# A change to a kernel

A Trainium2 kernel in raw Bass. Each change is traced through the code before it is run; then its result is given, and at the end why.

## The inputs

From the reference program:

~~~python
D_MODEL = 1024
BATCH = 1
SEQ = 256
DEPTH = 2
CHUNK = 64
Q_BLOCK = 128
EPS = 1e-6
NEG_INF = -1e30
GM_WIDTH = 512
GM_GROUPS = 4
GM_CH = GM_WIDTH // GM_GROUPS
GM_SPAN = 128
MLA_HEADS = 4
MLA_Q_RANK = 256
MLA_KV_RANK = 128
MLA_NOPE = 128
MLA_ROPE = 64
MLA_V = 128
ROPE_THETA = 10000.0
DIFF_HEADS = 4
DIFF_HEAD = 64
DIFF_V = 2 * DIFF_HEAD
REL_BUCKETS = 32
REL_MAX_DIST = 128
N_BRANCH = 3
BRANCH_WIDTH = 512
FFN_DENSE = 2816
N_EXPERTS = 8
TOP_K = 2
FFN_EXPERT = 3584
N_DENSE = (DEPTH + 1) // 2
N_MOE = DEPTH // 2
A_COLS = 2 * GM_WIDTH
C_Q_COLS = DIFF_HEADS * 2 * DIFF_HEAD
C_K_COLS = DIFF_HEADS * 2 * DIFF_HEAD
C_V_COLS = DIFF_HEADS * DIFF_V
IN_SIZES = (A_COLS, MLA_Q_RANK, MLA_KV_RANK, MLA_ROPE, C_Q_COLS, C_K_COLS, C_V_COLS)
IN_SPLITS = tuple(int(v) for v in np.cumsum(IN_SIZES)[:-1])
IN_WIDTH = int(sum(IN_SIZES))
kernel_name = 'hybrid_gmlp_mla_diffattn_moe_encoder'
~~~

The reference program's inputs, by name, type and shape:

~~~text
x: float32 [1, 256, 1024]
g_mix: float32 [2, 1024]
w_in: float32 [2, 1024, 3008]
gm_ln_g: float32 [2, 512]
gm_ln_b: float32 [2, 512]
gm_w_s: float32 [2, 4, 128, 128]
gm_b_s: float32 [2, 4, 128]
mla_g_cq: float32 [2, 256]
mla_g_ckv: float32 [2, 128]
mla_w_uq: float32 [2, 256, 768]
mla_w_ukv: float32 [2, 128, 1024]
diff_lq1: float32 [2, 64]
diff_lk1: float32 [2, 64]
diff_lq2: float32 [2, 64]
diff_lk2: float32 [2, 64]
diff_g_sub: float32 [2, 128]
rel_bias: float32 [32, 4]
w_gate: float32 [2, 3, 1024, 1024]
b_gate: float32 [2, 3, 1024]
w_branch: float32 [2, 3, 512, 1024]
w_o: float32 [2, 1024, 1024]
g_ffn: float32 [2, 1024]
ffn_w1: float32 [1, 1024, 2816]
ffn_w3: float32 [1, 1024, 2816]
ffn_w2: float32 [1, 2816, 1024]
moe_router: float32 [1, 1024, 8]
moe_w1: float32 [1, 8, 1024, 3584]
moe_w3: float32 [1, 8, 1024, 3584]
moe_w2: float32 [1, 8, 3584, 1024]
g_final: float32 [1024]
~~~

## The kernel

This version passes the check below. Parts that the changes do not touch are left out, as marked.

~~~python
import math
from contextlib import ExitStack
import concourse.bass as bass
from concourse import mybir
F32 = mybir.dt.float32
F32R = mybir.dt.float32r
I32 = mybir.dt.int32
ALU = mybir.AluOpType
ACT = mybir.ActivationFunctionType
AX = mybir.AxisListType
P = 128
TOKENS, D, DEPTH = 256, 1024, 2
NB = TOKENS // P
KD = D // P
# ... lines 15 to 20 left out
HD = 64
QC = NOPE + ROPE
CW = QR + KVR + ROPE
FD, FE, NE = 2816, 3584, 8
# ... lines 25 to 28 left out
SLOT = P
EXTRA = 2 * TOKENS // (SLOT + 1)
SLOTS = NE + EXTRA
# ... lines 32 to 40 left out
ORDER = [(p, m, q) for p, m in ((0, 0), (0, 1), (1, 0), (1, 1), (0, 2), (2, 0), (2, 1), (1, 2), (3, 0), (3, 1), (2, 2), (3, 2))
         for q in range(pair_units(p))]
UNITS = len(ORDER)
assert UNITS == 42 and pair_width(PAIRS - 1) == 512
def unit_end(p, m):
    return max(n for n, (p2, m2, _) in enumerate(ORDER) if (p2, m2) == (p, m))
TURNS = [10, 10, 19, 19, 31, 31, 37]
TAKEN = [14, 14, 23, 23, 35, 35, 40]
GATHERED = 31
# ... lines 50 to 56 stand in the diff
U0, V0 = 0, GM
C0 = 2 * GM
DQ0 = C0 + CW
DK0 = DQ0 + 2 * HEADS * HD
DV0 = DK0 + 2 * HEADS * HD
R_MIX = 0
R_FFN = R_MIX + DEPTH * KD
R_BG = R_FFN + DEPTH * KD
R_CQ = R_BG + DEPTH * 3 * KD
R_CKV = R_CQ + DEPTH * 2
# ... lines 67 to 72 stand in the diff
T_LOW = T_IOTA + SLOT
T_THR = T_LOW + NE * NE
T_EID = T_THR + NM
# ... lines 76 to 83 left out
G_BRS = [11, 12, 14, 15, 16, 17]
G_O = 18
# ... lines 86 to 91 left out
def group_units(g):
    if g >= G_O:
        return [MIX_UNITS - 4 + g - G_O, MIX_UNITS - 2 + g - G_O]
    first = sum(1 if i in G_BRS else 2 for i in range(g))
# ... lines 96 to 107 left out
USES = (
# ... lines 109 to 112 left out
def nth_use(key):
    at = [k for k, _ in USES].index(key)
    bank = USES[at][1]
# ... lines 116 to 118 left out
def encoder(nc, ins, out):
    ctx = ExitStack()
    with ctx:
        arena_bytes = 212480
        base = -(-nc.sbuf_base // 512) * 512
        ctx.enter_context(nc.sbuf_tensor("arena", [P, arena_bytes // 4], F32))
        def at(name, offset, shape, dtype=F32):
            size = 4
            for n in shape[1:]:
                size *= n
            assert offset + size <= arena_bytes, name
            return nc.alloc_sbuf_tensor_at(name, shape, dtype, offset=base + offset)
        place = [0]
        def keep(name, shape, dtype=F32):
            size = 4
            for n in shape[1:]:
                size *= n
            t = at(name, place[0], shape, dtype)
            place[0] += -(-size // 32) * 32
            return t
        X = keep("X", [P, NB, D])
        over_xn = place[0]
        xn = keep("xn", [P, NB, D])
# ... lines 142 to 147 stand in the diff
        tab = keep("tab", [P, T_W])
        pcol = keep("pcol", [P, ROWS])
        bgh = keep("bgh", [P, DEPTH * 3 * KD])
# ... lines 151 to 154 left out
        nss = keep("nss", [P, 5, 2, NB])
        eps = keep("eps", [P, 1])
        warm = keep("warm", [P, 5])
        nvar = keep("nvar", [P, 5, NB])
        nsd = keep("nsd", [P, 5, NB])
        nrs = keep("nrs", [P, 5, NB])
        st = keep("st", [P, 18, 8])
        rt = keep("rt", [P, KD, NE])
# ... lines 163 to 229 left out
        ehi = [w(f"ehi{i}", 8192 * i, [P, 2048], F32R) for i in range(EHI_WORK)]
# ... lines 231 to 236 left out
        eraw = [w(f"eraw{i}", a, [P, 2048]) for i, a in enumerate(at_unit)]
        elo = [w(f"elo{i}", a, [P, 2048], F32R) for i, a in enumerate(at_unit)]
        o += 8192 * (E_GATES + E_MERGED)
        hehi = w("hehi", o, [P, KD, SLOT], F32R)
        helo = w("helo", o + 4096, [P, KD, SLOT], F32R)
        Gm = w("Gm", o + 8192, [P, NB, SLOT])
        Gg = w("Gg", o + 9216, [P, NB, SLOT])
        GT = w("GT", o + 10240, [SLOT, NB, P])
        o += 11264
        ysb = at("ysb", over_h + 8192, [SLOT, D])
        hid = at("hid", over_h + 12288, [SLOT, PAIR])
        eahi = at("eahi", over_mask, [P, 8, SLOT], F32R)
        xs = xn[:, 0, :]
# ... lines 250 to 258 stand in the diff
        rank = keep("rank", [P, NB, NE])
        sel = keep("sel", [P, NB, NE])
        ex = keep("ex", [P, NB, NE])
        lmax = keep("lmax", [P, NB])
# ... lines 263 to 265 left out
        qS = keep("qS", [P, NB, SLOTS + 1])
# ... lines 267 to 290 left out
        big = [ctx.enter_context(nc.psum_tensor(f"big{i}", [P, 2, 512], F32)) for i in range(2)]
        small = ctx.enter_context(nc.psum_tensor("small", [P, 4, 512], F32))
        def sem(name):
            return ctx.enter_context(nc.semaphore(name))
# ... lines 295 to 303 left out
        unit_done = sem("unit_done")
        pair_free = [sem(f"pair_free{i}") for i in range(2)]
# ... lines 306 to 313 left out
        x_ready = sem("x_ready")
        ss_ready = sem("ss_ready")
        var_ready = sem("var_ready")
        sd_ready = sem("sd_ready")
        rs_ready = sem("rs_ready")
        eps_ready = sem("eps_ready")
        xn_ready = [sem(f"xn_ready{b}") for b in range(NB)]
        xg_ready = sem("xg_ready")
        norm_turned = sem("norm_turned")
# ... lines 323 to 355 left out
        fhi_ready = sem("fhi_ready")
        flo_ready = sem("flo_ready")
# ... lines 358 to 368 stand in the diff
        sel_ready = sem("sel_ready")
        pos_done = sem("pos_done")
        routed = sem("routed")
        eraw_in = [sem(f"eraw_in{i}") for i in range(RING)]
        ehi_ready = sem("ehi_ready")
        elo_ready = sem("elo_ready")
# ... lines 375 to 387 left out
        gather_done = sem("gather_done")
        he_ready = sem("he_ready")
# ... lines 390 to 394 left out
        hehi_ready = sem("hehi_ready")
# ... lines 396 to 441 left out
        NU = len(units)
# ... lines 443 to 449 left out
        def turn_tiles(t):
            p, half = divmod(t, 2)
            part = slice(4 * half, 4 * half + 4)
# ... lines 453 to 473 left out
        def _(sp):
            for b in range(NB):
                sp.dma_start(X[:, b, :], ins["x"][0, b * P:(b + 1) * P, :]).then_inc(x_in, 16)
# ... lines 477 to 479 left out
            for u in range(NU):
                src, kt, cols = units[u]
                if u >= RAW:
                    sp.wait_ge(unit_done, u - RAW + 1)
# ... lines 484 to 494 left out
            def load_expert(s, e, first=False):
                for n in range(UNITS):
                    if not first or n >= RING:
                        sp.wait_ge(eunit_done, UNITS * s + (n - RING + 1))
# ... lines 499 to 502 left out
                    elif n == E_GATES + E_MERGED:
                        sp.wait_ge(unit_done, NU)
                    sp.dma_start(unit_view(eraw[n % RING], n), expert_unit(e, n)).then_inc(eraw_in[n % RING], 16)
# ... lines 506 to 515 left out
        def _(pool):
# ... lines 517 to 529 left out
            pool.dma_start(rt[:, :, :], ins["moe_router"][0].rearrange("(k p) e -> p k e", p=P)).then_inc(router_in, 16)
# ... lines 531 to 536 left out
            for b, (c, keys) in enumerate(((0, P), (P, TOKENS))):
                src = bass.AP(skew, TOKENS - 1 - b * P, [[skew_row - 1, P], [width, HEADS], [1, keys]])
                pool.dma_start(bmask[:, :, c:c + keys], src).then_inc(bias_in, 16)
            pool.wait_ge(x_ready, 4)
            pool.memset(zeros[:, :], 0.0).then_inc(zero_ready, 1)
            pool.wait_ge(zero_ready, 1)
            for s in range(SLOTS + 1):
                pool.dma_start(xs_all[SLOT * s:SLOT * s + SLOT, :], zeros[:, :]).then_inc(zeroed, 16)
            for s in range(NE - 1, SLOTS):
                done = y_out if s == NE - 1 else zeroed
                pool.dma_start(y_all[SLOT * s:SLOT * s + SLOT, :], zeros[:, :]).then_inc(done, 16)
            pool.wait_ge(x_ready, 8)
            middle_weights(1)
            pool.wait_ge(mlo_ready, 2 * DEPTH)
# ... lines 551 to 562 stand in the diff
                    pool.indirect_dma_start(xs_all[:, :], bass.IndirectOffsetOnAxis(ap=rowi[:, c, b:b + 1], axis=0),
                                            xn[:, b, :], None).then_inc(scattered, 16)
            pool.wait_ge(scattered, 16 * 2 * NB)
            pool.wait_ge(gather_done, 2)
            def slot_in(s):
                pool.dma_start(xs, xs_all[bass.ds(SLOT * s, SLOT), :]).then_inc(xs_in, 16)
            slot_in(1)
            pool.tensor_tensor(mark[:, :], eps[:, :], eps[:, :], ALU.add).then_inc(marked, 1)
            pool.wait_ge(routed, 1)
            last = pool.value_load(metai[0:1, EXTRA:EXTRA + 1], min_val=NE - 1, max_val=SLOTS - 1)
            with pool.Fori(1, last + 1) as s:
                pool.wait_ge(marked, 2 * s - 1)
                pool.wait_ge(he_ready, 2 * s + 2)
                pool.tensor_tensor(mark[:, :], eps[:, :], eps[:, :], ALU.add).then_inc(marked, 1)
# ... lines 577 to 579 left out
                pool.tensor_tensor(mark[:, :], eps[:, :], eps[:, :], ALU.add).then_inc(marked, 1)
                pool.dma_start(y_all[bass.ds(SLOT * (s - 1), SLOT), :], ysb[:, :]).then_inc(y_out, 16)
            pool.wait_ge(marked, 2 * last + 1)
            pool.wait_ge(y_out, 16 * (last + 1))
            pool.tensor_tensor(mark[:, :], eps[:, :], eps[:, :], ALU.add).then_inc(marked, 1)
            for i in range(2 * NB):
# ... lines 586 to 588 left out
                pool.indirect_dma_start(ysb[:, :], None, y_all[:, :],
                                        bass.IndirectOffsetOnAxis(ap=rowi[:, c, b:b + 1], axis=0)).then_inc(early_in, 16)
                pool.wait_ge(early_in, 16 * (i + 1))
                pool.tensor_scalar(ysb[:, :], ysb[:, :], gch[:, c, b:b + 1], None, ALU.mult).then_inc(early_scaled, 1)
                pool.wait_ge(early_scaled, i + 1)
                pool.tensor_tensor(X[:, b, :], X[:, b, :], ysb[:, :], ALU.add).then_inc(early_added, 1)
        FIRST_LOADS = 2 + 4
        MIX_LOADS = 5
        BLOCK_COLS = ((0, P), (P, TOKENS))
        def gather_place(s, i):
            return small[:, 3 - i, :] if isinstance(s, int) and s == 0 else big[i][:, 1, :]
        def flat2(ap):
            return ap.rearrange("p a n -> p (a n)")
        @block.scalar
        def _(act):
            split = [0]
            def split_to(n):
                while split[0] <= min(n, NU - 1):
# ... lines 607 to 609 left out
                    if u >= HI:
                        act.wait_ge(unit_done, u - HI + 1)
                    act.activation(whi[u % HI][:, 0:kt, 0:cols], raw[u % RAW][:, 0:kt, 0:cols],
                                   ACT.Copy).then_inc(hi_ready, 1)
                    split[0] += 1
            def norm_stats(n, ready=None, count=0):
                act.activation(warm[:, n:n + 1], eps[:, :], ACT.Sqrt)
                for half in range(2):
                    for b in range(NB):
# ... lines 619 to 622 left out
                        part = slice(512 * half, 512 * half + 512)
                        i = act.activation(xn[:, b, part], X[:, b, part], ACT.Square,
                                           accum_out=nss[:, n, half, b:b + 1])
                i.then_inc(ss_ready, 1)
                act.wait_ge(var_ready, n + 1)
                act.activation(nsd[:, n, :], nvar[:, n, :], ACT.Sqrt, scale=1.0 / D, bias=eps[:, :]).then_inc(sd_ready, 1)
            def norm(n, gain, ready=None, count=0):
                norm_stats(n, ready, count)
                act.wait_ge(rs_ready, n + 1)
                act.activation(xn[:, 1, :], X[:, 1, :], ACT.Copy, scale=nrs[:, n, 1:2]).then_inc(xn_ready[1], 1)
                if n == 0:
                    split_to(0)
                    act.wait_ge(pcol_ready, 1)
                for k in range(KD):
                    q, j = k // 2, k % 2
                    act.wait_ge(norm_turned, 4 * n + q + 1)
                    act.activation(hhi[:, k, :], big[q // 2][:, q % 2, 256 * j:256 * j + 256], ACT.Copy,
                                   scale=pcol[:, gain + k:gain + k + 1]).then_inc(norm_hi, 1)
            def copy_small(l, use, dst, cols=512):
                bank, n = nth_use((l, use))
                act.wait_ge(filled[bank], n)
                act.activation(dst, small[:, bank, 0:cols], ACT.Copy).then_inc(freed[bank], 1)
            def round_small(l, use, dst, ready, scale=1.0):
                bank, n = nth_use((l, use))
                act.wait_ge(filled[bank], n)
                act.activation(dst, small[:, bank, :], ACT.Copy, scale=scale).then_inc(ready, 1)
            def gate(l, i):
                n, half = divmod(i, 2)
                g = G_GATES[i]
                act.wait_ge(unit_done, group_end(l, g))
# ... lines 653 to 658 left out
            def mixer(l):
# ... lines 660 to 665 left out
                act.wait_ge(unit_done, group_end(l, G_DQ))
                act.activation(flat2(qdT[:, :, :]), flat2(big[0][:, :, :]), ACT.Copy).then_inc(qd_ready, 1)
                split_to(u0 + 8)
                act.wait_ge(unit_done, group_end(l, G_C))
                act.activation(csb[:, :, :], big[0][:, :, 0:CW], ACT.Copy).then_inc(c_ready, 1)
                if l == 0:
                    act.wait_ge(dots_ready, 1)
                    act.activation(edots[:, :, :], dots[:, :, :], ACT.Exp).then_inc(edots_ready, 1)
                split_to(u0 + 10)
                act.wait_ge(cvar_ready, l + 1)
                act.activation(st[:, 2, 0:4], st[:, 1, 0:4], ACT.Sqrt).then_inc(csd_ready, 1)
                split_to(u0 + 12)
                act.wait_ge(unit_done, group_end(l, G_V))
                for b in range(NB):
                    i = act.activation(vsb[:, b, :], big[0][:, b, :], ACT.Gelu_apprx_tanh,
                                       accum_out=st[:, 0, b:b + 1])
                i.then_inc(gelu_v, 1)
                split_to(u0 + 14)
                act.wait_ge(unit_done, group_end(l, G_U))
                act.activation(usb[:, :, :], big[1][:, :, :], ACT.Gelu_apprx_tanh).then_inc(gelu_u, 1)
# ... lines 686 to 692 left out
                act.activation(st[:, 0, 6:8], st[:, 0, 2:4], ACT.Sqrt).then_inc(vsd, 1)
                split_to(u0 + 16)
                for j in range(2):
                    act.wait_ge(dmax_ready, 2 * l + j + 1)
                    for i in range(4 * j, 4 * j + 4):
                        for b, (c, keys) in enumerate(BLOCK_COLS):
                            n = 2 * (i % 4) + b
                            e = act.activation(sd[:, i, c:c + keys], sd[:, i, c:c + keys], ACT.Exp,
                                               bias=st[:, 10 + j, n:n + 1], accum_out=st[:, 8 + j, n:n + 1])
# ... lines 702 to 714 left out
                for h in range(HEADS):
                    for b, (c, keys) in enumerate(BLOCK_COLS):
                        n = 2 * h + b
                        e = act.activation(sm[:, h, c:c + keys], sm[:, h, c:c + keys], ACT.Exp,
                                           bias=st[:, 12, n:n + 1], accum_out=st[:, 13, n:n + 1])
# ... lines 720 to 743 left out
                act.activation(st[:, 6, :], st[:, 5, :], ACT.Sqrt).then_inc(odsd, 1)
# ... lines 745 to 753 left out
                for half in range(2):
                    split_to(u0 + 30 + half)
                    act.wait_ge(merged_ready, 4 * l + 3 + half)
                    part = slice(4 * half, 4 * half + 4)
                    act.activation(hhi[:, part, :], merged[:, part, :], ACT.Copy, scale=0.5).then_inc(mhi_ready, 1)
                split_to(u0 + MIX_UNITS)
            def dense():
                norm(1, R_FFN, x_ready, 0)
                for f in range(FSTEPS):
# ... lines 763 to 766 left out
                    act.wait_ge(unit_done, b + 2)
                    act.activation(flat2(fsil[:, 0:nt, :]), flat2(big[0][:, :, :])[:, 0:n], ACT.Silu).then_inc(fsil_ready, 1)
                    split_to(b + 6)
                    act.wait_ge(fh_ready, f + 1)
                    act.activation(fhi[f % 2][:, 0:nt, :], fh[:, 0:nt, :], ACT.Copy).then_inc(fhi_ready, 1)
                split_to(LAYER0_UNITS)
            act.wait_ge(eps_ready, 1)
# ... lines 774 to 782 stand in the diff
                    act.wait_ge(eunit_done, UNITS * s + hi_before(n))
                act.activation(ehi[HI_OF[n]][:, :], eraw[n % RING][:, :], ACT.Copy).then_inc(ehi_ready, 1)
            def gathered(s, i):
                act.wait_ge(gather_done, 2 * s + i + 1)
                act.activation(flat2(hehi[:, 4 * i:4 * i + 4, :]), gather_place(s, i),
                               ACT.Copy).then_inc(hehi_ready, 1)
            def outputs(s, first=False):
                act.wait_ge(eunit_done, UNITS * s + UNITS)
                act.activation(ysb[:, :], flat2(small[0:SLOT, 0:2, :]), ACT.Copy).then_inc(y_ready, 1)
            def turned(s, t):
                act.wait_ge(hid_turned, HE * s + t + 1)
                hi, _ = turn_tiles(t)
# ... lines 795 to 802 stand in the diff
                        act.wait_ge(y_out, 16 * s)
                        outputs(s - 1)
                    for p in range(PAIRS):
                        if n == unit_end(p, 0) + 4:
                            act.wait_ge(eunit_done, UNITS * s + unit_end(p, 0) + 1)
                            if p:
                                act.wait_ge(hid_turned, HE * s + 2 * p)
                            act.activation(hid[:, 0:pair_width(p)], flat2(big[0][0:SLOT, :, :])[:, 0:pair_width(p)],
                                           ACT.Silu).then_inc(sil_done, 1)
                    for t in range(HE):
                        if n == TAKEN[t]:
                            if first and t == HE - 1:
                                act.wait_ge(scattered, 16 * 2 * NB)
                            turned(s, t)
# ... lines 817 to 831 stand in the diff
            with act.Fori(1, last + 1) as s:
                slot(s)
# ... lines 834 to 836 left out
            for b in range(NB):
                act.wait_ge(x_ready, 12 + b + 1)
                act.dma_start(out[0, b * P:(b + 1) * P, :], xn[:, b, :]).then_inc(out_done, 16)
            act.wait_ge(out_done, 16 * NB)
        @block.vector
        def _(dve):
            steps = [0]
            def own(ins):
                steps[0] += 1
                ins.then_inc(dve_step, 1)
                dve.wait_ge(dve_step, steps[0])
            split = [0]
            def split_to(n):
                while split[0] <= min(n, NU - 1):
# ... lines 851 to 853 left out
                    dve.tensor_tensor(wlo[u % RAW][:, 0:kt, 0:cols], raw[u % RAW][:, 0:kt, 0:cols],
                                      whi[u % HI][:, 0:kt, 0:cols].bitcast(F32), ALU.subtract).then_inc(lo_ready, 1)
                    split[0] += 1
            def norm(n, gain=None):
                dve.wait_ge(ss_ready, n + 1)
                dve.tensor_tensor(nvar[:, n, :], nss[:, n, 0, :], nss[:, n, 1, :], ALU.add).then_inc(var_ready, 1)
                dve.wait_ge(sd_ready, n + 1)
                dve.reciprocal(nrs[:, n, :], nsd[:, n, :]).then_inc(rs_ready, 1)
                dve.wait_ge(rs_ready, n + 1)
                if gain is None:
                    return
                dve.tensor_scalar(xn[:, 0, :], X[:, 0, :], nrs[:, n, 0:1], None, ALU.mult).then_inc(xn_ready[0], 1)
                if n == 0:
                    split_to(0)
                for k in range(KD):
                    q, j = k // 2, k % 2
                    if not j:
                        dve.wait_ge(norm_hi, KD * n + k + 2)
                    i = dve.scalar_tensor_tensor(
                        hlo[:, k, :], big[q // 2][:, q % 2, 256 * j:256 * j + 256], pcol[:, gain + k:gain + k + 1],
                        hhi[:, k, :].bitcast(F32), ALU.mult, ALU.subtract)
                    if k % 4 == 3:
                        i.then_inc(pair_free[q // 2], 1)
# ... lines 877 to 880 left out
            def rest_small(l, use, dst, hi, hi_sem, hi_count, scale=1.0):
                bank = wait_filled(l, use)
                dve.wait_ge(hi_sem, hi_count)
                dve.scalar_tensor_tensor(dst, small[:, bank, :], scale, hi.bitcast(F32), ALU.mult,
                                         ALU.subtract).then_inc(freed[bank], 1)
            def negated_max(scores, dst, c, keys):
                return dve.tensor_reduce(dst, scores[:, :, c:c + keys], AX.X, ALU.max, negate=True)
            def rope(x1, x2, cos, sin, t1, t2, out1, out2):
                dve.tensor_tensor(t1, x1, cos, ALU.mult)
                own(dve.tensor_tensor(t2, x2, sin, ALU.mult))
                own(dve.tensor_tensor(out1, t1, t2, ALU.subtract))
# ... lines 892 to 897 left out
            def diff_scores(l, j):
                for i in range(4 * j, 4 * j + 4):
                    bank = wait_filled(l, f"D{i}")
                    dve.scalar_tensor_tensor(sd[:, i, :], small[:, bank, 0:SCORE], DIFF_SCALE, bmask[:, i // 2, :],
                                             ALU.mult, ALU.add).then_inc(freed[bank], 1)
                dve.wait_ge(freed[3], nth_use((l, f"D{4 * j + 3}"))[1])
# ... lines 904 to 909 stand in the diff
                if l == 0:
                    dve.wait_ge(first_in, 16 * FIRST_LOADS)
                    dve.tensor_copy(rb4[:, :, :], bc(rb[:, :], 2, [BUCKETS, HEADS, P])).then_inc(rb4_ready, 1)
                    for i in range(DEPTH):
                        for j in range(2):
                            part = slice(HD * i, HD * i + HD)
                            d = dve.tensor_tensor_reduce(csq[:, i, HD * j:HD * j + HD], lqk[:, 2 * j, part],
                                                         lqk[:, 2 * j + 1, part], 1.0, 0.0, ALU.mult, ALU.add,
# ... lines 918 to 924 left out
                dve.wait_ge(unit_done, group_end(l, G_DK))
                dve.tensor_copy(flat2(kdT[:, :, :]), flat2(big[1][:, :, :])).then_inc(kd_ready, 1)
# ... lines 927 to 947 left out
                dve.wait_ge(unit_done, group_end(l, G_DV))
                dve.tensor_copy(dv[:, :, :], big[1][:, :, :]).then_inc(dv_ready, 1)
# ... lines 950 to 1043 left out
                def branch(i):
# ... lines 1045 to 1047 left out
                    dve.wait_ge(unit_done, group_end(l, g))
# ... lines 1049 to 1052 left out
                    part = slice(4 * half, 4 * half + 4)
# ... lines 1054 to 1081 left out
                for i in range(2, 6):
                    split_to(u0 + last_unit(G_BRS[i]) + 2)
                    branch(i)
                    if i >= 4:
                        half = i - 4
                        part = slice(4 * half, 4 * half + 4)
                        dve.wait_ge(mhi_ready, 2 * l + half + 1)
                        dve.scalar_tensor_tensor(hlo[:, part, :], merged[:, part, :], 0.5, hhi[:, part, :].bitcast(F32),
# ... lines 1090 to 1102 stand in the diff
                        dve.tensor_tensor(part, part, big[g % 2][:, b, :], ALU.add).then_inc(x_ready, 1)
            def dense():
                norm(1, R_FFN)
                for f in range(FSTEPS):
# ... lines 1107 to 1111 left out
                    dve.wait_ge(unit_done, b + 4)
                    dve.wait_ge(fsil_ready, f + 1)
                    dve.tensor_tensor(flat2(fh[:, 0:nt, :]), flat2(fsil[:, 0:nt, :]), flat2(big[1][:, :, :])[:, 0:n],
# ... lines 1115 to 1117 left out
                    dve.tensor_tensor(flo[f % 2][:, 0:nt, :], fh[:, 0:nt, :], fhi[f % 2][:, 0:nt, :].bitcast(F32),
                                      ALU.subtract).then_inc(flo_ready, 1)
                split_to(LAYER0_UNITS)
                for half in range(2):
                    dve.wait_ge(unit_done, LAYER0_UNITS - 1 + half)
                    for b in range(NB):
                        part = X[:, b, 512 * half:512 * half + 512]
                        dve.tensor_tensor(part, part, small[:, 2 * b + half, :], ALU.add).then_inc(x_ready, 1)
            dve.memset(eps[:, :], EPS).then_inc(eps_ready, 1)
# ... lines 1127 to 1131 left out
            own(dve.tensor_copy(pcol[:, :], big[0][:, 0, 0:ROWS]))
            for i in range(DEPTH):
                dve.tensor_scalar(gsub[:, i:i + 1], pcol[:, R_SUB + i:R_SUB + i + 1], 1.0 - lambda_init(i), None, ALU.mult)
            dve.tensor_scalar(bgh[:, :], pcol[:, R_BG:R_BG + DEPTH * 3 * KD], 0.5, None, ALU.mult).then_inc(pcol_ready, 1)
# ... lines 1136 to 1151 stand in the diff
            p1, p2 = (t[:, :, :].rearrange("p b (e f) -> p b e f", e=NE) for t in (pair, pair2))
            dve.tensor_tensor(p1, other, mine, ALU.is_gt)
            own(dve.tensor_tensor(p2, other, mine, ALU.is_equal))
            own(dve.tensor_tensor(p2, p2, low, ALU.mult))
# ... lines 1156 to 1170 stand in the diff
                    i = dve.tensor_scalar(Gg[:, b, :], iota, qS[:, b, bass.ds(s, 1)], gS[:, b, bass.ds(s, 1)],
                                          ALU.is_equal, ALU.mult)
                i.then_inc(gg_ready, 1)
            def gathered(s, i):
                dve.wait_ge(hehi_ready, 2 * s + i + 1)
                dve.tensor_tensor(flat2(helo[:, 4 * i:4 * i + 4, :]), gather_place(s, i),
                                  flat2(hehi[:, 4 * i:4 * i + 4, :]).bitcast(F32), ALU.subtract).then_inc(he_ready, 1)
            def gate_values():
                dve.wait_ge(lexp_ready, 1)
                dve.wait_ge(sel_ready, 1)
                own(dve.tensor_tensor(ex[:, :, :], ex[:, :, :], sel[:, :, :], ALU.mult))
                own(dve.tensor_reduce(lsum[:, :], ex[:, :, :], AX.X, ALU.add))
# ... lines 1183 to 1211 left out
            def destinations():
                places = qS[:, :, 0:NE]
                eid = tab[:, T_EID:T_EID + NE]
                dve.tensor_scalar(row0[:, :], eid, float(SLOT), None, ALU.mult)
                dve.tensor_scalar(shift[:, :], idx[:, :], float(SLOT), float(SLOT * (NE - 1)), ALU.mult, ALU.add)
                own(dve.tensor_scalar(over[:, :, :], places, float(SLOT), None, ALU.is_ge))
                own(dve.tensor_tensor(shift[:, :], shift[:, :], row0[:, :], ALU.subtract))
# ... lines 1219 to 1221 left out
                for c in range(2):
                    own(dve.scalar_tensor_tensor(mine_t[:, :, :], rank[:, :, :], float(c), over[:, :, :],
                                                 ALU.is_equal, ALU.mult))
                    own(dve.tensor_reduce(rowf[:, c, :], mine_t[:, :, :], AX.X, ALU.add))
                    own(dve.scalar_tensor_tensor(mine_t[:, :, :], rank[:, :, :], float(c), gS[:, :, 0:NE],
# ... lines 1227 to 1239 stand in the diff
                dve.tensor_tensor(lo.rearrange("p a n -> p (a n)"), small[:, turn_bank(t), :],
                                  hi.rearrange("p a n -> p (a n)").bitcast(F32), ALU.subtract).then_inc(alo_ready, 1)
            def slot(s, first=False):
                for n in range(UNITS):
                    if not first or n >= EARLY:
                        unit_lo(s, n)
                    if n == 7 and first:
                        gate_values()
                    if n == 13 and first:
                        extra_slots()
                    if n == 19 and first:
                        destinations()
                    if n == 21 and first:
                        extra_places()
                    for p in range(PAIRS):
                        if n == unit_end(p, 1) + 3:
                            dve.wait_ge(eunit_done, UNITS * s + unit_end(p, 1) + 1)
                            dve.wait_ge(sil_done, PAIRS * s + p + 1)
                            cols = slice(0, pair_width(p))
                            dve.tensor_tensor(hid[:, cols], hid[:, cols], flat2(big[1][0:SLOT, :, :])[:, cols],
# ... lines 1260 to 1265 stand in the diff
            slot(0, first=True)
            dve.wait_ge(routed, 1)
            last = dve.value_load(metai[0:1, EXTRA:EXTRA + 1], min_val=NE - 1, max_val=SLOTS - 1)
# ... lines 1269 to 1272 left out
            dve.tensor_copy(GT[:, :, :].rearrange("j b t -> j (b t)"), small[0:SLOT, 2, 0:NB * P]).then_inc(gt_ready, 1)
            dve.wait_ge(early_added, 2 * NB)
            for i in range(4):
                half, b = divmod(i, 2)
                dve.wait_ge(spread_done, i + 1)
                part = X[:, b, 512 * half:512 * half + 512]
                dve.tensor_tensor(part, part, big[half][:, b, :], ALU.add).then_inc(spread_added, 1)
            norm(4)
            dve.wait_ge(fin_in, 16)
            for b in range(NB):
                dve.scalar_tensor_tensor(xn[:, b, :], X[:, b, :], nrs[:, 4, b:b + 1], gfin[:, :], ALU.mult,
                                         ALU.mult).then_inc(x_ready, 1)
        @block.tensor
        def _(pe):
            ident = tab[:, T_ID:T_ID + P]
            def mm3(o, sh, sl, mh, ml, start, stop, **kw):
                pe.matmul(o, sh, mh, start=start, stop=False, **kw)
                pe.matmul(o, sh, ml, start=False, stop=False, **kw)
                return pe.matmul(o, sl, mh, start=False, stop=stop, **kw)
            def token_unit(u, outs, ahi, alo, k0, first, last):
# ... lines 1293 to 1299 left out
                i.then_inc(unit_done, 1)
            def feature_unit(u, pr, ahi, alo, k0, first, last):
# ... lines 1302 to 1309 left out
                i.then_inc(unit_done, 1)
# ... lines 1311 to 1323 left out
            def turn(o, src, n=P):
                return pe.transpose(o, src, ident[0:n, 0:n])
# ... lines 1326 to 1334 left out
            def busy(count, o=small[:, 3, :]):
                for _ in range(count):
                    pe.matmul(o, ident, tab[:, 0:512], start=True, stop=True)
            def norm(n):
                if n == 2:
                    pe.wait_ge(fh_ready, FSTEPS)
                    busy(4, big[1][:, 1, :])
                elif n:
                    wait_out(n // 2, "DT0", "DT1")
                    busy(4)
                for k in range(KD):
                    q, j = k // 2, k % 2
                    for b in range(NB):
                        if k == 0:
                            pe.wait_ge(xn_ready[b], n + 1)
                        i = turn(big[q // 2][:, q % 2, 256 * j + P * b:256 * j + P * b + P], xn[:, b, k * P:k * P + P])
                    if j:
                        i.then_inc(norm_turned, 1)
# ... lines 1353 to 1518 left out
            def dense():
                norm(1)
                for f in range(FSTEPS + 1):
                    if f < FSTEPS:
                        b = ffn_base(f)
                        for m in range(2):
                            if f:
                                pe.wait_ge((fsil_ready, fh_ready)[m], f)
                            for j in range(2):
                                if f == 0 and m == 0:
                                    pe.wait_ge(pair_free[j], 2)
                                feature_unit(b + 2 * m + j, m, hhi, hlo, 4 * j, j == 0, j == 1)
# ... lines 1531 to 1536 left out
            pe.wait_ge(rows_in, 16 * (1 + len(ROW_LOADS)))
            turn(big[0][:, 0, 0:ROWS], prow[:, :], ROWS).then_inc(pcol_turned, 1)
            pe.wait_ge(pcol_ready, 1)
# ... lines 1540 to 1560 stand in the diff
            pe.matmul(small[:, 1, NE:2 * NE], ones[:, :], sel[:, 0, :], start=True, stop=False)
            pe.matmul(small[:, 1, NE:2 * NE], tri, sel[:, 1, :], start=False, stop=True)
            pe.matmul(small[:, 1, 2 * NE:3 * NE], ones[:, :], sel[:, 0, :], start=True, stop=False)
            pe.matmul(small[:, 1, 2 * NE:3 * NE], ones[:, :], sel[:, 1, :], start=False, stop=True).then_inc(pos_done, 1)
# ... lines 1565 to 1579 stand in the diff
                        pe.wait_ge(alo_ready, HE * s + (HE if p == PAIRS - 1 else 2 * p + 1 + q // 2))
                        if n == unit_end(0, 2) - 3 and not first:
# ... lines 1582 to 1584 left out
                    pe.wait_ge(elo_ready, UNITS * s + n + 1)
                    hi, lo = unit_view(ehi[HI_OF[n]], n), unit_view(elo[n % RING], n)
                    for k in range(tiles):
                        t = tiles * q + k
                        if m < 2:
                            for half in range(pair_width(p) // 512):
                                cols = slice(512 * half, 512 * half + 512)
                                i = mm3(big[m][0:SLOT, half, :], hehi[:, t, :], helo[:, t, :], hi[:, k, cols], lo[:, k, cols],
                                        t == 0, t == KD - 1)
# ... lines 1594 to 1600 left out
                    for t in range(HE):
# ... lines 1602 to 1606 left out
                        for k in range(4):
                            c = 512 * (t % 2) + k * P
                            i = turn(small[:, turn_bank(t), SLOT * k:SLOT * k + SLOT], hid[:, c:c + P], SLOT)
                        i.then_inc(hid_turned, 1)
                    if n == GATHERED:
                        pe.wait_ge(xs_in, 16 * (s + 1))
                        for j in range(2):
# ... lines 1614 to 1621 stand in the diff
            slot(0, first=True)
            pe.wait_ge(routed, 1)
            last = pe.value_load(metai[0:1, EXTRA:EXTRA + 1], min_val=NE - 1, max_val=SLOTS - 1)
            with pe.Fori(1, last + 1) as s:
                slot(s)
            pe.wait_ge(he_ready, 2 * last + 4)
            pe.wait_ge(gg_ready, 1)
            for b in range(NB):
                i = turn(small[0:SLOT, 2, b * P:b * P + P], Gg[:, b, :])
# ... lines 1631 to 1682 left out
~~~

## The check

Each version is built for the chip and then run in the instruction-level simulator with its race detector on. The run must end, and the outputs must be finite and agree with the reference within bounds. A version can fail by a data race, a semaphore race, a deadlock, NaN or inf, wrong values, a read of memory that it has not written, or a refusal by the build. The simulator fills memory that was never written with NaN and refuses most reads of bytes that still belong to an earlier tile. The race detector takes semaphore waits and drains, with what follows from them, as order. Queue order serves between TensorE's matmuls and transposes, except in the row-tile case below; on another engine it does not order a compute instruction's write after an earlier compute instruction's read, whatever the distance. It also counts as data races, when nothing orders them, two engines on one PSUM bank and 32-partition quadrant, reads included; two matmuls from different row tiles of one tiling mode into one bank and quadrant; and two Pool instructions in which different Q7 cores both read or both write the same 16 partitions, the cores being counted from each operand's start partition. A wait on an engine's compute instruction covers its earlier compute instructions. Most reads of SBUF or PSUM bytes last written under another tensor's name are refused, padding included.

## Change 1, to the kernel above

~~~diff
--- before.py
+++ after.py
@@ -50,7 +50,7 @@
 HE_TAKEN = [39, 40]
 HE = 2 * PAIRS - 1
 RING, EHI, EHI_WORK = 14, 4, 3
-EARLY = 3
+EARLY = 2
 HI_OF = [n % 4 if n < 36 else (n - 36) % 3 for n in range(UNITS)]
 def hi_before(n):
     return max(m - UNITS * (m >= n) for m in range(UNITS) if HI_OF[m] == HI_OF[n]) + 1
@@ -67,6 +67,7 @@
 R_SUB = R_CKV + DEPTH
 R_BS = R_SUB + DEPTH
 ROWS = R_BS + DEPTH * 4
+G_ROUTE = R_FFN + KD
 T_ID = 0
 T_TRI = T_ID + P
 T_IOTA = T_TRI + P
@@ -142,6 +143,7 @@
         over_h = place[0]
         hhi = keep("hhi", [P, KD, TOKENS], F32R)
         hlo = keep("hlo", [P, KD, TOKENS], F32R)
+        hT = at("hT", over_h, [P, KD, TOKENS])
         over_mask = place[0]
         bmask = keep("bmask", [P, HEADS, SCORE])
         mmask = keep("mmask", [P, SCORE])
@@ -250,9 +252,6 @@
         last_hi = at("last_hi", over_xn + 4096, [P, 4, SLOT], F32R)
         last_lo = at("last_lo", over_xn + 6144, [P, 4, SLOT], F32R)
         place[0] = work + o
-        rhi = keep("rhi", [P, KD, NE], F32R)
-        rlo = keep("rlo", [P, KD, NE], F32R)
-        lgT = keep("lgT", [NE, TOKENS])
         lg = keep("lg", [P, NB, NE])
         pair = keep("pair", [P, NB, NE * NE])
         pair2 = keep("pair2", [P, NB, NE * NE])
@@ -358,11 +357,9 @@
         router_in = sem("router_in")
         moe_in = sem("moe_in")
         fin_in = sem("fin_in")
-        rhi_ready = sem("rhi_ready")
-        rlo_ready = sem("rlo_ready")
+        xt_act = sem("xt_act")
+        xt_dve = sem("xt_dve")
         logits_done = sem("logits_done")
-        lgt_ready = sem("lgt_ready")
-        logits_turned = sem("logits_turned")
         counts_read = sem("counts_read")
         lmax_ready = sem("lmax_ready")
         lexp_ready = sem("lexp_ready")
@@ -551,12 +548,12 @@
             row = ins["g_ffn"][DEPTH - 1:DEPTH, :].to_broadcast([P, D])
             pool.dma_start(gffn[:, :], row).then_inc(moe_in, 16)
             pool.wait_ge(moe_in, 16)
-            pool.wait_ge(norm_turned, 16)
             for b in range(NB):
                 pool.wait_ge(xn_ready[b], 4)
                 pool.tensor_tensor(xn[:, b, :], xn[:, b, :], gffn[:, :], ALU.mult).then_inc(xg_ready, 1)
             row = ins["g_final"].rearrange("(a d) -> a d", a=1).to_broadcast([P, D])
             pool.dma_start(gfin[:, :], row).then_inc(fin_in, 16)
+            pool.wait_ge(xg_ready, NB)
             pool.wait_ge(rows_ready, 1)
             for c in range(2):
                 for b in range(NB):
@@ -774,9 +771,6 @@
             mixer(0)
             dense()
             mixer(1)
-            act.wait_ge(router_in, 16)
-            act.activation(rhi[:, :, :], rt[:, :, :], ACT.Copy).then_inc(rhi_ready, 1)
-            norm(3, R_FFN + KD, x_ready, 8)
             def unit_hi(s, n):
                 act.wait_ge(eraw_in[n % RING], 16 * (UNITS // RING * s + n // RING + 1))
                 if not (isinstance(s, int) and s == 0 and n < EHI):
@@ -795,8 +789,16 @@
                 act.activation(hi.rearrange("p a n -> p (a n)"), small[:, turn_bank(t), :], ACT.Copy).then_inc(ahi_ready, 1)
             def slot(s, first=False):
                 for n in range(UNITS):
+                    if first and n == EHI - 1:
+                        act.wait_ge(logits_done, 1)
                     if first and n == EARLY:
-                        act.wait_ge(logits_done, 1)
+                        act.wait_ge(unit_done, NU)
+                    if first and n == 5:
+                        act.wait_ge(lmax_ready, 1)
+                        for b in range(NB):
+                            i = act.activation(ex[:, b, :], lg[:, b, :], ACT.Exp, bias=lmax[:, b:b + 1],
+                                               scale=nrs[:, 3, b:b + 1])
+                        i.then_inc(lexp_ready, 1)
                     if not first or n >= EARLY:
                         unit_hi(s, n)
                     if n == 3 and not first:
@@ -817,15 +819,32 @@
                     if n in HE_TAKEN:
                         act.wait_ge(eunit_done, UNITS * s + unit_end(PAIRS - 1, 1) + 1)
                         gathered(s + 1, HE_TAKEN.index(n))
-            act.wait_ge(unit_done, NU)
             for n in range(EARLY):
+                act.wait_ge(unit_done, NU - 3 + n)
                 unit_hi(0, n)
-            act.wait_ge(lmax_ready, 1)
+            act.activation(warm[:, 3:4], eps[:, :], ACT.Sqrt)
+            def squares(half):
+                for b in range(NB):
+                    act.wait_ge(x_ready, 8 + 2 * half + b + 1)
+                    part = slice(512 * half, 512 * half + 512)
+                    i = act.activation(xn[:, b, part], X[:, b, part], ACT.Square, accum_out=nss[:, 3, half, b:b + 1])
+                return i
+            squares(0)
+            for k in range(0, KD, 2):
+                act.wait_ge(norm_turned, 12 + k // 2 + 1)
+                act.activation(hT[:, k, :], small[:, k // 2, 0:256], ACT.Copy,
+                               scale=pcol[:, G_ROUTE + k:G_ROUTE + k + 1]).then_inc(xt_act, 1)
+            squares(1).then_inc(ss_ready, 1)
+            act.wait_ge(var_ready, 4)
+            act.activation(nsd[:, 3, :], nvar[:, 3, :], ACT.Sqrt, scale=1.0 / D, bias=eps[:, :]).then_inc(sd_ready, 1)
+            for i in range(2):
+                act.wait_ge(gather_done, i + 1)
+                for k in range(4 * i, 4 * i + 4):
+                    a = act.activation(hehi[:, k, :], gather_place(0, i)[:, SLOT * (k % 4):SLOT * (k % 4) + SLOT], ACT.Copy,
+                                       scale=pcol[:, G_ROUTE + k:G_ROUTE + k + 1])
+                a.then_inc(hehi_ready, 1)
             for b in range(NB):
-                i = act.activation(ex[:, b, :], lg[:, b, :], ACT.Exp, bias=lmax[:, b:b + 1])
-            i.then_inc(lexp_ready, 1)
-            for i in range(2):
-                gathered(0, i)
+                act.activation(xn[:, b, :], X[:, b, :], ACT.Copy, scale=nrs[:, 3, b:b + 1]).then_inc(xn_ready[b], 1)
             slot(0, first=True)
             act.wait_ge(routed, 1)
             last = act.value_load(metai[0:1, EXTRA:EXTRA + 1], min_val=NE - 1, max_val=SLOTS - 1)
@@ -904,6 +923,10 @@
                 m = st[:, 10 + j, :].rearrange("p (i b) -> p i b", b=2)
                 negated_max(sd[:, 4 * j:4 * j + 4, :], m[:, :, 0], 0, P)
                 negated_max(sd[:, 4 * j:4 * j + 4, :], m[:, :, 1], P, TOKENS).then_inc(dmax_ready, 1)
+            def unit_lo(s, n):
+                dve.wait_ge(ehi_ready, UNITS * s + n + 1)
+                dve.tensor_tensor(elo[n % RING][:, :], eraw[n % RING][:, :],
+                                  ehi[HI_OF[n]][:, :].bitcast(F32), ALU.subtract).then_inc(elo_ready, 1)
             def mixer(l):
                 u0 = l * LAYER0_UNITS
                 norm(2 * l, R_MIX + KD * l)
@@ -1090,13 +1113,12 @@
                                                  ALU.mult, ALU.subtract).then_inc(mlo_ready, 1)
                 split_to(u0 + MIX_UNITS)
                 if l:
-                    dve.wait_ge(rhi_ready, 1)
-                    dve.tensor_tensor(rlo[:, :, :], rt[:, :, :], rhi[:, :, :].bitcast(F32),
-                                      ALU.subtract).then_inc(rlo_ready, 1)
                     dve.memset(ones[:, :], 1.0)
                     dve.memset(qS[:, :, :], -1.0)
                     dve.memset(gS[:, :, :], 0.0)
                 for g in (G_O, G_O + 1):
+                    if l:
+                        unit_lo(0, g - G_O)
                     dve.wait_ge(unit_done, group_end(l, g))
                     for b in range(NB):
                         part = X[:, b, 512 * (g - G_O):512 * (g - G_O) + 512]
@@ -1136,16 +1158,12 @@
             mixer(0)
             dense()
             mixer(1)
-            norm(3, R_FFN + KD)
-            def unit_lo(s, n):
-                dve.wait_ge(ehi_ready, UNITS * s + n + 1)
-                dve.tensor_tensor(elo[n % RING][:, :], eraw[n % RING][:, :],
-                                  ehi[HI_OF[n]][:, :].bitcast(F32), ALU.subtract).then_inc(elo_ready, 1)
-            unit_lo(0, 0)
+            for k in range(1, KD, 2):
+                dve.wait_ge(norm_turned, 12 + k // 2 + 1)
+                dve.tensor_scalar(hT[:, k, :], small[:, k // 2, 256:512], pcol[:, G_ROUTE + k:G_ROUTE + k + 1], None,
+                                  ALU.mult).then_inc(xt_dve, 1)
             dve.wait_ge(logits_done, 1)
-            dve.tensor_copy(lgT[:, :], small[0:NE, 0, 0:TOKENS]).then_inc(lgt_ready, 1)
-            dve.wait_ge(logits_turned, 1)
-            own(dve.tensor_copy(lg[:, :, :], small[:, 1, 0:NB * NE].rearrange("p (b e) -> p b e", b=NB)))
+            own(dve.tensor_copy(lg[:, :, :], big[0][:, :, 0:NE]))
             low = bc(tab[:, T_LOW:T_LOW + NE * NE].rearrange("p (e f) -> p e f", e=NE), 1, [P, NB, NE, NE])
             mine = bc(lg[:, :, :], 3, [P, NB, NE, NE])
             other = bc(lg[:, :, :], 2, [P, NB, NE, NE])
@@ -1156,15 +1174,17 @@
             own(dve.tensor_tensor(p1, p1, p2, ALU.add))
             own(dve.tensor_reduce(rank[:, :, :], p1, AX.X, ALU.add))
             dve.tensor_scalar(sel[:, :, :], rank[:, :, :], 2.0, None, ALU.is_lt).then_inc(sel_ready, 1)
-            dve.tensor_reduce(lmax[:, :], lg[:, :, :], AX.X, ALU.max, negate=True).then_inc(lmax_ready, 1)
+            own(dve.tensor_reduce(lmax[:, :], lg[:, :, :], AX.X, ALU.max, negate=True))
+            norm(3)
+            dve.tensor_tensor(lmax[:, :], lmax[:, :], nrs[:, 3, :], ALU.mult).then_inc(lmax_ready, 1)
             dve.wait_ge(pos_done, 1)
             places = small[:, 1, 0:NB * NE].rearrange("p (b e) -> p b e", b=NB)
             own(dve.scalar_tensor_tensor(pos[:, :, :], places, 1.0, sel[:, :, :], ALU.add, ALU.mult))
             own(dve.tensor_scalar(qS[:, :, 0:NE], pos[:, :, :], -1.0, None, ALU.add))
             iota = tab[:, T_IOTA:T_IOTA + SLOT]
-            def picked(s):
-                for b in range(NB):
-                    i = dve.tensor_scalar(Gm[:, b, :], iota, qS[:, b, bass.ds(s, 1)], None, ALU.is_equal)
+            def picked():
+                for b in range(NB):
+                    i = dve.tensor_scalar(Gm[:, b, :], iota, qS[:, b, 0:1], nrs[:, 3, b:b + 1], ALU.is_equal, ALU.mult)
                 i.then_inc(g_ready, 1)
             def gated(s):
                 for b in range(NB):
@@ -1227,13 +1247,15 @@
                                                  ALU.is_equal, ALU.mult))
                     own(dve.tensor_reduce(gch[:, c, :], mine_t[:, :, :], AX.X, ALU.add))
                 dve.tensor_copy(rowi[:, :, :], rowf[:, :, :]).then_inc(rows_ready, 1)
-            picked(0)
+            picked()
             dve.tensor_copy(counts[:, :], small[:, 1, NB * NE:(NB + 1) * NE]).then_inc(counts_read, 1)
-            unit_lo(0, 1)
             for i in range(2):
-                gathered(0, i)
-            for n in range(2, EARLY):
-                unit_lo(0, n)
+                dve.wait_ge(hehi_ready, i + 1)
+                for k in range(4 * i, 4 * i + 4):
+                    d = dve.scalar_tensor_tensor(helo[:, k, :], gather_place(0, i)[:, SLOT * (k % 4):SLOT * (k % 4) + SLOT],
+                                                 pcol[:, G_ROUTE + k:G_ROUTE + k + 1], hehi[:, k, :].bitcast(F32),
+                                                 ALU.mult, ALU.subtract)
+                d.then_inc(he_ready, 1)
             def turned(s, t):
                 dve.wait_ge(ahi_ready, HE * s + t + 1)
                 hi, lo = turn_tiles(t)
@@ -1260,6 +1282,8 @@
                                               ALU.mult).then_inc(act_done, 1)
                     for t in range(HE):
                         if n == TAKEN[t]:
+                            if first and t == 0:
+                                dve.wait_ge(xg_ready, NB)
                             turned(s, t)
                     if n in HE_TAKEN:
                         gathered(s + 1, HE_TAKEN.index(n))
@@ -1540,21 +1564,21 @@
             mixer(0)
             dense()
             mixer(1)
-            norm(3)
             wait_out(1, *(f"{n}{j}" for n in ("PV", "DT") for j in range(2)))
-            busy(2)
-            for p in range(2):
-                pe.wait_ge(pair_free[p], 4)
-            pe.wait_ge(rlo_ready, 1)
+            busy(3)
+            pe.wait_ge(x_ready, 12)
             for k in range(KD):
-                i = mm3(small[0:NE, 0, 0:TOKENS], rhi[:, k, :], rlo[:, k, :], hhi[:, k, :], hlo[:, k, :],
-                        k == 0, k == KD - 1)
+                for b in range(NB):
+                    i = turn(small[:, k // 2, 256 * (k % 2) + P * b:256 * (k % 2) + P * b + P], X[:, b, k * P:k * P + P])
+                if k % 2:
+                    i.then_inc(norm_turned, 1)
+            pe.wait_ge(router_in, 16)
+            for k in range(KD):
+                pe.wait_ge((xt_act, xt_dve)[k % 2], k // 2 + 1)
+                for b in range(NB):
+                    i = pe.matmul(big[0][:, b, 0:NE], hT[:, k, b * P:b * P + P], rt[:, k, :], start=k == 0, stop=k == KD - 1)
             i.then_inc(logits_done, 1)
-            pe.wait_ge(lgt_ready, 1)
-            for b in range(NB):
-                i = turn(small[:, 1, NE * b:NE * b + NE], lgT[:, b * P:b * P + P], NE)
-            i.then_inc(logits_turned, 1)
-            busy(2)
+            busy(3)
             pe.wait_ge(sel_ready, 1)
             tri = tab[:, T_TRI:T_TRI + P]
             pe.matmul(small[:, 1, 0:NE], tri, sel[:, 0, :], start=True, stop=True)
@@ -1565,15 +1589,15 @@
             def gather(i):
                 for k in range(4):
                     for b in range(NB):
-                        m = pe.matmul(gather_place(0, i)[:, SLOT * k:SLOT * k + SLOT], xn[:, b, (4 * i + k) * P:(4 * i + k + 1) * P],
+                        m = pe.matmul(gather_place(0, i)[:, SLOT * k:SLOT * k + SLOT], X[:, b, (4 * i + k) * P:(4 * i + k + 1) * P],
                                       Gm[:, b, :], start=b == 0, stop=b == NB - 1)
                 m.then_inc(gather_done, 1)
             def slot(s, first=False):
                 for n in range(UNITS):
                     p, m, q = ORDER[n]
                     tiles = unit_view(ehi[HI_OF[n]], n).shape[1]
-                    if n == 0:
-                        pe.wait_ge(he_ready, 2 * s + 2)
+                    if n in (0, 2):
+                        pe.wait_ge(he_ready, 2 * s + 1 + n // 2)
                     if m < 2 and q == 0 and p:
                         pe.wait_ge((sil_done, act_done)[m], PAIRS * s + p)
                     if m == 2:
@@ -1614,8 +1638,7 @@
                             for k in range(4):
                                 i = turn(big[j][:, 1, SLOT * k:SLOT * k + SLOT], xs[:, (4 * j + k) * P:(4 * j + k + 1) * P])
                             i.then_inc(gather_done, 1)
-            busy(1)
-            pe.wait_ge(xg_ready, NB)
+            busy(2)
             pe.wait_ge(g_ready, 1)
             for i in range(2):
                 gather(i)
~~~

### Trace

**Step 1. The hunks in order.**
- `EARLY` goes from 3 to 2. `G_ROUTE = R_FFN + KD` is added as a column index into `pcol`.
- `hT` [P, 8, 256] F32 is placed at `over_h`, 8192 bytes, the bytes of `hhi`.
- `rhi`, `rlo` and `lgT` go, with `rhi_ready`, `rlo_ready`, `lgt_ready` and `logits_turned`. `xt_act` and `xt_dve` come in.
- Pool drops `norm_turned` 16, and waits on `xg_ready` NB before the scatter.
- ACT: `norm(3)` is replaced by two early `unit_hi`, the squares, four copies from `small` to `hT`, scaled copies to `hehi`, and `xn` written from X. Exp moves to n == 5.
- DVE: `unit_lo` moves up and runs inside mixer(1). Four copies from `small` to `hT` are added, `lg` comes from `big[0]`, `norm(3)` has no gain, `picked` is scaled, and `helo` is written with gain.
- PE: X is turned into `small` banks 0 to 3, the logits are fp32 matmuls into `big[0]`, the gather reads X, and `he_ready` is waited for in two parts.

**Step 2. `hT` on the bytes of `hhi`.** The size is 8·256·4 = 8192 bytes. `ysb` begins at `over_h + 8192` and `hid` at `over_h + 12288`, so neither overlaps it. `hhi` is last read by PE in the four output units. The first `hT` write waits for `norm_turned` 13, incremented by a PE transpose later than those units, and a wait on an engine's compute instruction covers its earlier compute instructions. DVE's read of `hhi` for `hlo` came before `mlo_ready`. PE reads `hT` under the name it was written by, each tile after `xt_act` or `xt_dve` reaches k // 2 + 1. The address of `ehi[3]` is in left-out lines. ACT passes `logits_done` at n == 2, before unit 3 in any case. No fault in this step.

**Step 3. Early `unit_hi` and `unit_lo`.** ACT waits `unit_done >= NU - 3` for n = 0 and NU - 2 for n = 1, where the old code waited for NU. Does `ehi[0]` overlap a weight buffer still in use? The value of `HI` and the work layout are left out. The two counts suit a ring of four with NU a multiple of four, but the printed lines do not decide it.

Can this hang? DVE in mixer(1) at g = `G_O` waits for `ehi_ready` 1. ACT gives it after unit NU - 4. That unit needs no later DVE work, and both engines finished their weight splits in `split_to(u0 + MIX_UNITS)`. `unit_lo(0, 1)` needs unit NU - 3, which likewise needs no later DVE work. There is no cycle.

**Step 4. X ready counts.** `x_ready` is 8 after the dense layer. DVE brings it to 9 and 10 for half 0, then 11 and 12. `squares(0)` waits for 9 and 10, `squares(1)` for 11 and 12. PE waits for 12 before turning X. These counts fit.

**Step 5. The turned X in PSUM.** PE runs
`turn(small[:, k // 2, 256 * (k % 2) + P * b : ...], X[:, b, ...])` and increments `norm_turned` at each odd k. Three earlier norms gave 12.
- k = 0, 1: bank 0, columns 0:256 and 256:512, then `norm_turned` = 13.
- k = 4, 5: bank 2, then 15.
- k = 6, 7: bank 3, then 16.

ACT, for even k:
`act.wait_ge(norm_turned, 12 + k // 2 + 1)` then reads `small[:, k // 2, 0:256]`.
DVE, for odd k:
`dve.wait_ge(norm_turned, 12 + k // 2 + 1)` then reads `small[:, k // 2, 256:512]`.

With k = 0 on ACT and k = 1 on DVE, both wait for 13 and both then read bank 0 on all 128 partitions. `small` is [P, 4, 512] F32, so its second index is one 2 KiB bank and the column halves share that bank. The question is whether anything orders the two reads.

**Step 6. Search for an order.** Before the loop ACT has `squares(0)`, which waits for `x_ready` 10. DVE enters its loop after incrementing `x_ready` to 12. Inside the loops ACT increments only `xt_act` and DVE only `xt_dve`, and only PE waits on those. DVE's first later wait that depends on ACT is `logits_done`, after all four of its reads. ACT's next waits on DVE work after its copies are `x_ready` 11 and 12 in `squares(1)`, whose increments precede DVE's reads. PE's `norm_turned` releases both sides at once.

The removed norm chained its readers: DVE waited for `norm_hi` at k + 2, ACT's count for that same bank, before reading. The new loops have no such wait. The Trainium skill's PSUM page says collisions go by bank and 32-partition quadrant, at disjoint columns too, and include a ScalarE read against a VectorE read. The check counts exactly that as a data race. Banks 1, 2 and 3 repeat it for k = 2/3, 4/5 and 6/7.

**Step 7. Logits and positions.** The logits go to `big[0][:, b, 0:8]`, one bank per b, so interleaving b over k keeps each group alone in its bank. DVE reads them after `logits_done`. `busy(3)` then overwrites `small` bank 3, whose readers PE has already covered through `xt_act` 4 and `xt_dve` 4. `rt` is waited for by `router_in`. Both operands are plain F32. These close.

**Step 8. Gather and later waits.** ACT reads `small` bank 3 at `gather_done` 1, and DVE reads it after `hehi_ready` 1, so that pair is ordered, as is bank 2 with count 2. The contrast with step 5 is plain. PE's `he_ready` counts are 1 at n = 0 and 2 at n = 2 for slot 0, where unit 2 begins the second half of the k tiles. The factor `nrs` enters through `Gm`, and the gain through `pcol`. `lmax` is scaled by `nrs` and Exp uses `scale=nrs`, which matches normalised logits. Ranking ignores a positive per-token scale. `xn_ready[b]` reaches 4 from ACT, and Pool's scatter follows `xg_ready` NB.

**Step 9. Weighing.** Step 5 holds on every schedule, since the missing order is in the code and not in timing. Step 3 leaves only an unseen layout. No build rule is broken in the printed lines, and no cycle appeared. The expected first failure is a data race between ACT and DVE reading `small` bank 0 while forming `hT`.

Verdict before the run: it fails with a data race (chance of passing: 4 in 100).

### Result

The version failed with a data race.

~~~text
PsumBankConflict: PSUM bank conflict (core 0): Activation READ(small) and the earlier DVE READ(small) both use PSUM bank 4, partitions 0-31, and nothing orders them: the earlier instruction is DVE instruction #396 and engine Activation is only synchronized with DVE instructions through #395.
Prior Instruction I-3199 : DVE TensorScalarPtr wait:S[norm_turned]>=13 out=[dt.float32@hT_53_set+256:[[2048, 128], [1, 256]]] in=[dt.float32@small_set+256:[[2048, 128], [1, 256]], dt.float32@pcol_57_set+25:[[96, 128], [1, 1]]] op0=AluOpType.mult reverse0=False op1=AluOpType.bypass reverse1=False apply_transpose=False is_tensor_scalar_addr=False is_scalar_tensor_tensor=False is_tensor_tensor_scan=False negate_second_output=False  update:S[xt_dve]++1
Current Instruction I-1951 : ACT Activation wait:S[norm_turned]>=13 out=[dt.float32@hT_53_set:[[2048, 128], [1, 256]]] in=[dt.float32@small_set:[[2048, 128], [1, 256]], 0, dt.float32@pcol_57_set+24:[[96, 128], [1, 1]], 0] func=ActivationFunctionType.Copy  update:S[xt_act]++1
~~~

## Trying a fix

Steps 5 and 6 found this fault: DVE #396 reads `small` columns 256:512 and ACT columns 0:256, in PSUM bank 4, both after only `norm_turned` 13. Waiting on `xt_act` orders DVE after ACT in all four banks; ACT can take the next bank meanwhile.

~~~diff
--- before.py
+++ after.py
@@ -1160,5 +1160,5 @@
             mixer(1)
             for k in range(1, KD, 2):
-                dve.wait_ge(norm_turned, 12 + k // 2 + 1)
+                dve.wait_ge(xt_act, k // 2 + 1)
                 dve.tensor_scalar(hT[:, k, :], small[:, k // 2, 256:512], pcol[:, G_ROUTE + k:G_ROUTE + k + 1], None,
                                   ALU.mult).then_inc(xt_dve, 1)
~~~

ACT increments `xt_act` after its own `norm_turned` wait, so counts 1 to 4 give DVE both the finished transposes and the finished ACT read of that bank. ACT's copies need no later DVE work, and `x_ready` is 12 by then, so no cycle arises. The later increments of `xt_act` follow the counted ones on ACT. The remaining risks are the unseen layout under the early `unit_hi` calls and a hidden fault in the routing or gather. Chance of passing: 82 in 100.

The patched version passed the check.

The pass confirms that the wait on `xt_act` removes the conflict in all four banks. This cures the fault: the two reads of one bank must be ordered anyway. It gives up the overlap of ACT and DVE within a bank, and leaves that between neighbouring banks. The early `unit_hi` calls passed too, but no run tested them alone. The patched version was not run on a chip.

## Why change 1 failed

The rule comes from the check and from the Trainium skill's PSUM page: two engines' reads conflict per bank and 32-partition quadrant, whatever the columns. Before the change, the call of `norm(3)` protected such reads: DVE waited for `norm_hi` at `KD * n + k + 2` first.

A chip would be harmed whenever the reads overlap, which one shared wait invites: the page measured `PSUM_COLLISION` and wrong data for ScalarE and VectorE reads, disjoint columns included.

The trace in hindsight. The trace's forecast was right. Steps 5 and 6 decided it.

Step 2 is false in "ACT passes `logits_done` at n == 2": `EHI` is 4, so `EHI - 1` is 3, and the wait stands at n == 3, still before `unit_hi` of unit 3.

Step 3 rested on left-out lines for the work layout and `HI`, and its "suit a ring of four" is a guess. The patched version keeps those early units and passed, which settles it for the simulator only.

To carry over. When a change splits the evacuation of PSUM between ScalarE and VectorE, check by bank and quadrant, not by column, that a wait, direct or through another engine, orders any two reads of one bank and quadrant; a shared wait on the PE's count does not order them against each other.
